# A change to a kernel

A Trainium2 kernel in raw Bass. Each change is traced through the code before it is run; then its result is given, and at the end why.

## The inputs

From the reference program:

~~~python
D_MODEL = 1024
BATCH = 1
SEQ = 256
DEPTH = 1
N_Q_HEADS = 8
N_KV_HEADS = 2
HEAD_DIM = 64
WINDOW = 128
ATTN_BLOCK = WINDOW
ROPE_THETA = 10000.0
MLSTM_HEADS = 4
MLSTM_HEAD_DIM = 128
MLSTM_CHUNK = 64
CONV_WIDTH = 4
D_FF = -(-8 * D_MODEL // (3 * 256)) * 256
NORM_EPS = 1e-6
ATTN_Q_WIDTH = N_Q_HEADS * HEAD_DIM
ATTN_KV_WIDTH = N_KV_HEADS * HEAD_DIM
MLSTM_WIDTH = MLSTM_HEADS * MLSTM_HEAD_DIM
IN_SPLIT_SIZES = (ATTN_Q_WIDTH, ATTN_KV_WIDTH, ATTN_KV_WIDTH,
                  MLSTM_WIDTH, MLSTM_WIDTH, MLSTM_WIDTH, MLSTM_WIDTH,
                  MLSTM_HEADS, MLSTM_HEADS, D_MODEL, D_MODEL)
IN_WIDTH = sum(IN_SPLIT_SIZES)
MIX_A = D_MODEL // 2
MIX_B = D_MODEL - MIX_A
CHUNK = 128
A_GROUPS = 4
A_GROUP_DIM = MIX_A // A_GROUPS
B_HEAD_DIM = 64
B_HEADS = MIX_B // B_HEAD_DIM
LORA_W = 64
LORA_A = 64
LORA_G = 160
RWKV_COLS = 3 * MIX_B + LORA_W + LORA_A + LORA_G
IN_COLS = 2 * MIX_A + RWKV_COLS
ALPHA = (2 * DEPTH) ** 0.25
BETA = (8 * DEPTH) ** -0.25
def setup_inputs(seed=0):
    out = dict(first_inputs(seed))
    for name, value in second_inputs(seed + 1).items():
        if name != "x":
            out[name + "_2"] = value
    return out
def setup_inputs(seed=0):
    import zlib
    import numpy as np
    out = dict(_drawn_inputs(seed))
    spreads = {}
    factors = {'conv_b': 8.0,
     'attn_sinks': 8.0,
     'mlstm_norm_w': 3.187,
     'g_post_ffn': 2.826,
     'emb_ln_b_2': 2.793,
     'b_ada_2': 4.908,
     'sg_ln_g_2': 29.749,
     'sg_ln_b_2': 64.0,
     'b_s_2': 6.971,
     'w_up_2': 8.0,
     'a0_2': 8.0,
     'a_up_2': 2.899,
     'k_k_2': 23.105,
     'k_a_2': 7.474,
     'r_k_2': 2.978,
     'lnx_g_2': 27.967,
     'lnx_b_2': 64.0,
     'ln1_b_2': 2.819,
     'ln2_b_2': 2.906}
    for name, (base, spread) in spreads.items():
        noise = np.random.default_rng([zlib.crc32(name.encode()), seed]).standard_normal(out[name].shape)
        drawn = base * np.exp(spread * noise) if base else spread * noise
        out[name] = __import__('jax').numpy.asarray(drawn.astype(out[name].dtype))
    for name, factor in factors.items():
        out[name] = (out[name] * factor).astype(out[name].dtype)
    return out
~~~

## The kernel

This version passes the check below. Parts that the changes do not touch are left out, as marked.

~~~python
import math
import numpy as np
import concourse.bass as bass
from concourse import mybir
from contextlib import ExitStack
S = 256
D = 1024
P = 128
MT = S // P
KT = D // P
FF = 2816
FT = FF // P
# ... lines 13 to 106 left out
def build(nc, A, out):
    fp = mybir.dt.float32
# ... lines 109 to 112 left out
    with ctx:
        sems = {}
        def sem(name):
            if name not in sems:
                sems[name] = ctx.enter_context(nc.semaphore(name))
            return sems[name]
# ... lines 119 to 125 left out
        ARENA = 20592
# ... lines 127 to 140 left out
        acc = sb("acc", [P, D])
        xt = sb("xt", [P, MT, D])
        xn = sb("xn", [P, MT * D])
        bc = sb("bc", [P, 4, D])
        bcs = sb("bcs", [P, 3, 512])
        bsm = sb("bsm", [P, 16])
        gg = sb("gg", [P, D])
        cst = sb("cst", [P, CONST_N])
        v1, n1 = first_rows(ROWS1)
        v2, n2 = first_rows(ROWS2)
        v1T = sb("v1T", [P, n1])
# ... lines 152 to 156 left out
        st = sb("st", [P, 256])
# ... lines 158 to 162 left out
        ident = C("ident")
# ... lines 164 to 180 left out
        yah, yal = rounded("yah", ARENA, [4, S]), rounded("yal", ARENA + 1024, [4, S])
# ... lines 182 to 186 left out
        sm1 = xn[:, :].rearrange("p (h n) -> p h n", h=8)
# ... lines 188 to 191 left out
        rows = xn[:, :].rearrange("p (r n) -> p r n", r=8)
# ... lines 193 to 219 left out
        gK = xn[:, :].rearrange("p (q w n) -> p q w n", q=16, w=2)
# ... lines 221 to 239 left out
        gv = xn[:, 0:1024].rearrange("p (m n) -> p m n", m=MT)
        gu = xn[:, 1024:2048].rearrange("p (m n) -> p m n", m=MT)
        bank = [ctx.enter_context(nc.psum_tensor(f"bank{i}", [P, 512], fp)) for i in range(8)]
# ... lines 243 to 246 left out
        IN1 = {"o_if": (2304, 520), "qm": (768, 512), "km": (1280, 512), "vm": (1792, 512), "qa": (0, 512),
               "kva": (512, 256), "g0": (2824, 512), "g1": (3336, 512), "g2": (3848, 512), "g3": (4360, 512)}
        IN2 = {"pu": (0, 512), "pv": (512, 512), "r": (1024, 512), "k": (1536, 512), "v": (2048, 512),
               "lora": (2560, 288)}
        def sources(name):
            if name in IN1 or name in IN2:
                w, (c0, n) = (A["w_in"], IN1[name]) if name in IN1 else (A["w_in_2"], IN2[name])
                nk = {"kva": 4, "o_if": 1}.get(name, 2)
# ... lines 255 to 278 left out
        place, order, split_n, pairs = {}, [], 0, 0
        total = [0] * RAW
        def with_piece(name):
            at = ITEMS.index(name) + 1
# ... lines 283 to 285 left out
        for name in ITEMS:
# ... lines 287 to 297 left out
            if with_piece(name):
# ... lines 299 to 301 left out
                if name == "wo0":
# ... lines 303 to 314 left out
        ready = [("dve", b + 1) for b in range(len(order))]
        of_split = {o[6]: b for b, o in enumerate(order) if o[6] is not None}
        HELD = HL + 2
        def weight_place(g):
# ... lines 319 to 327 stand in the diff
            return hx[:, 4:8, :].rearrange("p t n -> p (t n)") if d == 1 else acc[:, :]
        def turn_banks(u):
            p = place["lora"][0] % 2
            return [bank[i] for i in ((2 * p, 2 * p + 1, 2 - 2 * p, 3 - 2 * p) if u == 2 else (4, 5, 6, 7))]
        block = ctx.enter_context(nc.Block())
        def prepare_on(eng, me, name, part=slice(None)):
            for b in sorted(at_block[name] + at_block.get(with_piece(name), []))[part]:
# ... lines 335 to 338 left out
                if g is not None:
                    eng.wait_ge(sem("hi_ready"), g + 1)
                    hi, lo = weight_place(g)
                    eng.tensor_tensor(lo[:, 0:nk * width], raw[:, b % RAW, 0:nk * width],
                                      hi[:, 0:nk * width].bitcast(fp), ALU.subtract)\
# ... lines 344 to 350 left out
                if k == 0:
# ... lines 352 to 355 left out
                    if d > 1 and d != 4:
                        eng.wait_ge(sem("piece_done"), d)
# ... lines 358 to 384 left out
        def _(pool):
# ... lines 386 to 395 left out
            def gate_bias(d):
# ... lines 397 to 399 left out
                else:
                    pool.wait_ge(sem("piece_done"), d)
                pool.memset(part_acc(d), 0.0).then_inc(sem("pads"), 1)
                pool.wait_ge(sem("pads"), 8 + GATES.index(d))
                pool.wait_ge(sem("spreads"), 16 * (BIAS_AT[d] - 1))
                pool.dma_start(part_acc(d)[0:1, :], A[("b_ada", "b_ada_2")[i]][0:1, c0:c0 + D]).then_inc(sem("spreads"), 16)
            pool.wait_ge(sem("piece_done"), 2)
# ... lines 407 to 432 left out
            for l in range(1, 5):
                if l > 2:
                    pool.wait_ge(sem("inv_done"), INV_DONE[f"x{l - 2}h1"])
                pool.tensor_tensor(inv[3 + l % 2], gB[:, :, 0, :],
                                   C(f"o{2 << l}").unsqueeze(1).to_broadcast([P, 16, L]), ALU.mult)\
# ... lines 438 to 456 left out
        def _(act):
            chain = [0]
            def step(ins):
                chain[0] += 1
                ins.then_inc(sem("act_chain"), 1)
                act.wait_ge(sem("act_chain"), chain[0])
            def item(name):
                pair, _, z = place[name]
                act.wait_ge(sem("blocks_done"), z)
                return bank[2 * (pair % 2)], bank[2 * (pair % 2) + 1]
            def freed(name, ins):
                ins.then_inc(sem(f"pair{place[name][0] % 2}_free"), 1)
# ... lines 469 to 481 left out
            vectors(0, ROWS1, v1)
            def split(name, part=slice(None)):
                for b in at_block[name][part]:
# ... lines 485 to 492 left out
            def scale_h(u):
                g = gain[:, u, :]
                sh = modT[:, u // 2, (24 if u % 2 else 0):(32 if u % 2 else 8)]
                for half in range(2):
                    act.wait_ge(sem("gain_ready"), u + 2 if u else half + 1)
                    act.wait_ge(sem("hx_turned"), 4 * u + 2 * half + 1)
                    for k in (4 * half, 4 * half + 2):
                        act.activation(hx[:, k, :], turn_banks(u)[2 * half][:, 128 * (k % 4):128 * (k % 4) + 256],
                                       ACT.Identity, bias=sh[:, k:k + 1], scale=g[:, k:k + 1])\
                           .then_inc(sem("hx_even"), 1)
                    for n in (2 * half, 2 * half + 1):
                        act.wait_ge(sem("hx_even"), 4 * u + n + 1)
                        act.wait_ge(sem("hx_odd"), 4 * u + n + 1)
                        act.activation(hh[:, 2 * n:2 * n + 2, :], hx[:, 2 * n:2 * n + 2, :], ACT.Copy)\
                           .then_inc(sem("hh_ready"), 1)
# ... lines 508 to 513 left out
            for m in range(MT):
                act.activation(xn[:, m * D:(m + 1) * D], xt[:, m, :], ACT.Square,
# ... lines 516 to 519 left out
            for m in range(MT):
                act.activation(xn[:, m * D:(m + 1) * D], xt[:, m, :], ACT.Copy, scale=st[:, 4 + m:5 + m])\
                   .then_inc(sem("xn_ready"), 1)
            split("o_if", slice(0, 4))
            scale_h(0)
# ... lines 525 to 551 left out
            r_i, r_f, r_l = rows[0:4, 0, :], rows[0:4, 1, :], rows[0:4, 2, :]
# ... lines 553 to 575 left out
            act.activation(rows[0:4, 4, :], rows[0:4, 4, :], ACT.Exp).then_inc(sem("rows_exp"), 1)
            act.activation(rows[0:4, 5, :], rows[0:4, 5, :], ACT.Exp).then_inc(sem("rows_exp"), 1)
            act.activation(rows[0:4, 6, :], rows[0:4, 6, :], ACT.Exp, scale=-1.0).then_inc(sem("rows_exp"), 1)
            act.activation(rows[0:4, 2, 16:20], rows[0:4, 2, 16:20], ACT.Exp).then_inc(sem("rows_exp"), 1)
            split("kva")
# ... lines 581 to 591 left out
            kva_ = item("kva")
# ... lines 593 to 595 left out
            freed("kva", act.activation(va[:, 1, :], kva_[1][:, 128:256], ACT.Copy))
# ... lines 597 to 623 left out
            def take_intra(m, at):
                for h2 in range(2):
                    act.wait_ge(sem("intra_done"), 2 * m + h2 + 1)
                    act.activation(intra[:, m, 2 * h2:2 * h2 + 2, :],
                                   bank[at + h2][:, 0:258].rearrange("p (h n) -> p h n", h=2),
                                   ACT.Copy).then_inc(sem("intra_ready"), 1)
# ... lines 630 to 632 left out
            take_intra(0, 6)
            split("ba0", slice(1, 2))
            take_turned(4, 6)
            split("ba1", slice(0, 1))
            branch_gates(3)
            split("ba1", slice(1, 2))
            def normalise(m):
                q = slice(112 + 4 * m, 116 + 4 * m)
                act.wait_ge(sem("hvar_ready"), 2 * m + 1)
                act.activation(st[:, q], st[:, q], ACT.Sqrt).then_inc(sem("hstd_ready"), 1)
                act.wait_ge(sem("hvar_ready"), 2 * m + 2)
                for h in range(HM):
                    n = 4 * m + h
# ... lines 646 to 658 stand in the diff
            for m in range(MT):
                act.wait_ge(sem("ym_turned"), m + 1)
                act.activation(ymh[:, :, m * P:(m + 1) * P], bank[6 + m][:, :].rearrange("p (i n) -> p i n", i=4),
                               ACT.Copy).then_inc(sem("ymh_ready"), 1)
            split("bm1")
            split("wo0", slice(0, 2))
            for n in range(2):
# ... lines 666 to 668 left out
                split("wo0", slice(2 + n, 3 + n))
            split("wo1")
# ... lines 671 to 687 left out
            w0 = item("wo0")
            for m in range(MT):
                square(w0[m], 120 + 2 * m)
            w1 = bank[2 * (place["wo1"][0] % 2):2 * (place["wo1"][0] % 2) + 2]
            for m in range(MT):
                if m == 0:
                    act.wait_ge(sem("rows_done"), 1)
                else:
                    item("wo1")
                square(w1[m], 121 + 2 * m)
                post_std(0, m)
                split("ff0", slice(2 * m, 2 * m + 1))
                act.wait_ge(sem("x_added"), m + 1)
                act.activation(xn[:, m * D:(m + 1) * D], xt[:, m, :], ACT.Square, scale=1 / 32,
# ... lines 702 to 705 left out
                split("ff0", slice(2 * m + 1, 2 * m + 2))
            scale_h(1)
# ... lines 708 to 736 left out
            scale_h(2)
# ... lines 738 to 862 left out
            scale_h(3)
# ... lines 864 to 869 left out
        def _(dve):
            chain = [0]
            def step(ins):
                chain[0] += 1
                ins.then_inc(sem("dve_chain"), 1)
                dve.wait_ge(sem("dve_chain"), chain[0])
            def item(name):
                pair, _, z = place[name]
                dve.wait_ge(sem("blocks_done"), z)
                return bank[2 * (pair % 2)], bank[2 * (pair % 2) + 1]
            def freed(name, ins):
                ins.then_inc(sem(f"pair{place[name][0] % 2}_free"), 1)
            def bcast(ap, n):
                return ap.unsqueeze(len(ap.shape)).to_broadcast(list(ap.shape) + [n])
            def prepare(name, part=slice(None)):
                prepare_on(dve, "dve", name, part)
# ... lines 886 to 888 left out
            def rms_rows(n):
                dve.wait_ge(sem("squares"), 2 * n + 2)
                step(TS(st[:, 2:4], st[:, 0:2], 1.0 / D, EPS, ALU.mult, ALU.add))
                step(dve.reciprocal(st[:, 2:4], st[:, 2:4]))
                dve.nop().then_inc(sem("var_ready"), 1)
            def pair_wait(name):
# ... lines 895 to 901 stand in the diff
                        dst, src = gg[:, 512 * h:512 * h + 512], bank[at + h][:, :]
                        ins = dve.tensor_copy(dst, src) if gpost is None else \
                            TT(dst, src, gpost[:, 512 * h:512 * h + 512], ALU.mult)
                        if h == 0:
                            step(ins)
                elif d == 1:
                    t = slice(c0 // P + 4, c0 // P + 8)
                    ins = TT(modT[:, i, t], bank[3][:, 0:4], bmod[:, i, t], ALU.add)
                else:
# ... lines 911 to 917 stand in the diff
                step(TS(gain[:, u, k0:k1], sc, 1.0, None, ALU.add))
                if b is not None:
                    sh = modT[:, i, c0 - 8:c0]
                    step(TT(st[:, 228:236], b, gain[:, u, :], ALU.mult))
                    step(TT(sh, sh, st[:, 228:236], ALU.add))
                if g is not None:
                    step(TT(gain[:, u, k0:k1], gain[:, u, k0:k1], g[:, k0:k1], ALU.mult))
                dve.nop().then_inc(sem("gain_ready"), 1)
            def column(name):
                return v2T[:, v2[name][0]:v2[name][1]]
            def scale_h(u, between=None, first_half=None):
                sh = modT[:, u // 2, (24 if u % 2 else 0):(32 if u % 2 else 8)]
                for half in range(2):
                    dve.wait_ge(sem("hx_turned"), 4 * u + 2 * half + 2)
                    for k in (4 * half + 1, 4 * half + 3):
                        TS(hx[:, k, :], turn_banks(u)[2 * half + 1][:, 128 * (k % 4 - 1):128 * (k % 4 - 1) + 256],
                           gain[:, u, k:k + 1], sh[:, k:k + 1], ALU.mult, ALU.add).then_inc(sem("hx_odd"), 1)
                    if between and half == 0:
                        between()
                    for n in (2 * half, 2 * half + 1):
                        t = slice(2 * n, 2 * n + 2)
                        dve.wait_ge(sem("hx_odd"), 4 * u + n + 1)
                        dve.wait_ge(sem("hh_ready"), 4 * u + n + 1)
                        TT(hl[:, t, :], hx[:, t, :], hh[:, t, :].bitcast(fp), ALU.subtract)\
                            .then_inc(sem("h_ready"), 1)
                    if first_half and half == 0:
                        first_half()
# ... lines 945 to 949 left out
            step(dve.tensor_copy(v1T[:, :], bank[2][:, 0:n1]))
            step(dve.tensor_copy(bmod[:, 0, :], bank[2][:, P:P + 48]))
            collect_part(0)
            prepare("c3")
            prepare("o_if", slice(0, 2))
            g_pre = v1T[:, v1["g_pre_mix"][0]:v1["g_pre_mix"][1]]
            dve.wait_ge(sem("half_done"), 1)
            step(TT(modT[:, 0, 8:12], bank[1][:, 0:4], bmod[:, 0, 8:12], ALU.add))
            gains(0, g_pre, 0, 4)
            def second_half():
                collect_part(1)
                gains(0, g_pre, 4, 8)
            scale_h(0, second_half)
# ... lines 963 to 973 left out
            dve.wait_ge(sem("dve_chain"), chain[0])
# ... lines 975 to 977 left out
            step(TS(red, red, ROUND, None, ALU.subtract))
# ... lines 979 to 988 left out
            dve.wait_ge(sem(f"pair{place['o_if'][0] % 2}_free"), place["o_if"][0] // 2 + 1)
# ... lines 990 to 992 left out
            for t in range(8):
# ... lines 994 to 1000 left out
                else:
                    dve.wait_ge(sem(f"pair{place[name][0] % 2}_free"), place[name][0] // 2 + 1)
                w = lambda j: v1T[:, v1["conv_w"][0] + 8 * j + t:v1["conv_w"][0] + 8 * j + t + 1]
                cb = v1T[:, v1["conv_b"][0] + t:v1["conv_b"][0] + t + 1]
# ... lines 1005 to 1009 left out
            def row(i):
                return rows[0:4, i, :]
            def chunked(i):
                return rows[0:4, i, :].rearrange("p (c n) -> p c n", c=NCH)
# ... lines 1014 to 1018 left out
            step(STT(row(1), row(1), 0.0, row(2), ALU.min, ALU.subtract))
            step(dve.tensor_tensor_scan(row(3), resets[0:4, 0, :], row(1), 0.0, ALU.mult, ALU.add))
            step(TT(row(0), row(0), row(3), ALU.subtract))
            prepare("qa", slice(0, 1))
            step(dve.tensor_tensor_scan(row(6), resets[0:4, 1, :], row(0), 0.0, ALU.add, ALU.max))
            bl = rows[0:4, 2, 0:4]
            amax, mnew, mprev, dcy = (rows[0:4, 2, 4 * i:4 * i + 4] for i in range(1, 5))
# ... lines 1026 to 1032 left out
            step(TT(dcy, dcy, mnew, ALU.subtract))
            prepare("qa", slice(1, 2))
            step(TT(chunked(4), chunked(4), bcast(mnew, L), ALU.subtract))
# ... lines 1036 to 1038 left out
            step(TT(row(5), row(5), row(6), ALU.subtract))
            step(TT(row(7), row(3), row(6), ALU.subtract))
            dve.nop().then_inc(sem("rows_ready"), 1)
            prepare("qa", slice(2, 4))
            prepare("kva", slice(0, 5))
            def rotate_q(m):
# ... lines 1045 to 1047 left out
                cos = cossin[:, m, 1, :].unsqueeze(1).to_broadcast([P, 8, 32])
                sin = cossin[:, m, 0, :].unsqueeze(1).to_broadcast([P, 8, 32])
# ... lines 1050 to 1055 left out
                for g in range(HG):
                    step(TT(q4[:, g, :, 0, :], fa[:, g, :, 0, :], fb[:, g, :, 1, :], ALU.subtract))
                    step(TT(q4[:, g, :, 1, :], fa[:, g, :, 1, :], fb[:, g, :, 0, :], ALU.add))
                dve.nop().then_inc(sem("qr_ready"), 1)
            def rotate_k(m):
# ... lines 1061 to 1064 left out
                cos = cossin[:, m, 1, :].unsqueeze(1).to_broadcast([P, HG, 32])
                sin = cossin[:, m, 0, :].unsqueeze(1).to_broadcast([P, HG, 32])
                for f in range(2):
                    step(TT(fa[:, :, f, :], v[:, :, f, :], cos, ALU.mult))
                    step(TT(fb[:, :, f, :], v[:, :, f, :], sin, ALU.mult))
                step(TT(k4[:, :, 0, :], fa[:, :, 0, :], fb[:, :, 1, :], ALU.subtract))
                step(TT(k4[:, :, 1, :], fa[:, :, 1, :], fb[:, :, 0, :], ALU.add))
# ... lines 1072 to 1078 stand in the diff
                    step(TT(wT[:, 2 * h2 + h, :, :],
                            bank[4 + h2][:, 256 * h:256 * h + 256].rearrange("p (m n) -> p m n", m=MT),
# ... lines 1081 to 1086 stand in the diff
            rotate_q(0)
            prepare("g1", slice(1, 5))
            pair_wait("qa")
            rotate_q(1)
# ... lines 1091 to 1102 left out
            def masked_scores(m, sm, hb, n):
                mask = C("attn")[:, 256 - n:256]
                for b in range(HQ // hb):
                    dve.wait_ge(sem("s_done"), (0 if m == 0 else 2) + b + 1)
                    bk = bank[6 + b if m == 0 else 2 + b]
                    TT(sm[:, hb * b:hb * b + hb, :], bk[:, :].rearrange("p (h n) -> p h n", h=hb),
                       mask.unsqueeze(1).to_broadcast([P, hb, n]), ALU.add).then_inc(sem("s_masked"), 1)
            def score_max(m, sm):
# ... lines 1111 to 1114 left out
                step(TT(st[:, 48 + 8 * m:56 + 8 * m], sink, mx, ALU.subtract))
# ... lines 1116 to 1123 left out
            collect_part(2)
            prepare("g3", slice(0, 1))
            dve.wait_ge(sem("wT_ready"), 8)
            for h2 in range(2):
                dve.wait_ge(sem("ms_done"), h2 + 1)
                TT(sw[:, 2 * h2:2 * h2 + 2, :, :],
                   bank[6 + h2][:, :].rearrange("p (h m n) -> p h m n", h=2, m=MT),
                   wT[:, 2 * h2:2 * h2 + 2, :, :], ALU.mult).then_inc(sem("sw_ready"), 1)
            def take_kv(c):
                for h2 in range(2):
                    dve.wait_ge(sem("kv_done"), 2 * c + h2 + 1)
                    for h in range(2 * h2, 2 * h2 + 2):
                        src = bank[(4, 6, 6)[c] + h2][:, 129 * (h % 2):129 * (h % 2) + 129]
# ... lines 1137 to 1156 left out
            def take_inter(m):
                for h2 in range(2):
                    dve.wait_ge(sem("inter_done"), 2 * m + h2 + 1)
                    dve.wait_ge(sem("intra_ready"), 2 * m + h2 + 1)
                    for h in range(2 * h2, 2 * h2 + 2):
                        ins = STT(intra[:, m, h, :], bank[6 + h2][:, 129 * (h % 2):129 * (h % 2) + 129],
                                  st[:, 64 + 16 * m + 8 + h:64 + 16 * m + 9 + h], intra[:, m, h, :],
                                  ALU.mult, ALU.add)
                        if h % 2:
                            ins.then_inc(sem("inter_used"), 1)
                        else:
                            step(ins)
# ... lines 1169 to 1193 left out
                         ALU.mult, ALU.mult))
                dve.nop().then_inc(sem("hvar_ready"), 1)
            def weigh_y(m):
# ... lines 1197 to 1218 stand in the diff
            head_shift(1)
            prepare("bm0", slice(0, 1))
            dve.wait_ge(sem("gT_ready"), 4)
            for n in range(4):
                dve.wait_ge(sem(f"pair{place[f'g{n}'][0] % 2}_free"), place[f"g{n}"][0] // 2 + 1)
            def by_gate(name, at):
# ... lines 1225 to 1227 left out
                dve.nop().then_inc(sem(f"pair{place[name][0] % 2}_free"), 1)
            weigh_y(1)
            by_gate("ba0", 0)
            for m in range(MT):
                t = slice(m * P, (m + 1) * P)
                dve.wait_ge(sem("ymh_ready"), m + 1)
                TT(yml[:, :, t], bank[6 + m][:, :].rearrange("p (i n) -> p i n", i=4), ymh[:, :, t].bitcast(fp),
                   ALU.subtract).then_inc(sem("ym_split"), 1)
# ... lines 1236 to 1240 left out
            def branch_low(n):
                t = slice(4 * n, 4 * n + 4)
                dve.wait_ge(sem("mgh_ready"), n + 1)
                TT(merged[1][:, t, :], gT[:, t, :], merged[0][:, t, :].bitcast(fp), ALU.subtract)\
                    .then_inc(sem("merged_ready"), 1)
            by_gate("ba1", 4)
            prepare("bm1")
            prepare("wo0", slice(0, 1))
            by_gate("bm0", 8)
            branch_sum(0)
            prepare("wo0", slice(1, 2))
            branch_low(0)
            prepare("wo0", slice(2, 3))
            by_gate("bm1", 12)
            branch_sum(1)
            prepare("wo0", slice(3, 4))
# ... lines 1257 to 1260 left out
            def weighed(m, h, src):
                c = slice(512 * h, 512 * h + 512)
                step(TT(xn[:, D * m + 512 * h:D * m + 512 * h + 512], src[:, :], gg[:, c], ALU.mult))
# ... lines 1264 to 1266 left out
            def add_rows(m):
                step(STT(xt[:, m, :], xn[:, D * m:D * m + D], st[:, 124 + m:125 + m], xt[:, m, :], ALU.mult, ALU.add))
            prepare("wo0", slice(4, 8))
            prepare("wo1")
            dve.wait_ge(sem("spreads"), 7 * 16)
            collect_part(4, bc[:, 0, :])
            w0 = item("wo0")
# ... lines 1274 to 1277 left out
            dve.nop().then_inc(sem(f"pair{place['wo0'][0] % 2}_free"), 1)
            w1 = bank[2 * (place["wo1"][0] % 2):2 * (place["wo1"][0] % 2) + 2]
            for m in range(MT):
                dve.wait_ge(sem("post_squares"), 3 + m)
                weighed(m, 1, w1[m])
                post_rstd(0, m)
                if m:
# ... lines 1285 to 1297 stand in the diff
            prepare("ff0", slice(3, 4))
            def feed_forward(letter, down, n, gpost):
                names = ITEMS
                for j in range(FT // 2):
                    name = f"{letter}{j}"
                    at = names.index(name) + 1
# ... lines 1304 to 1314 left out
                    dve.nop().then_inc(sem(f"pair{place[name][0] % 2}_free"), 1)
                    dve.wait_ge(sem("ffh_ready"), q + 1)
                    t = slice(2 * j, 2 * j + 2)
                    TT(ffl[:, t, :], ffp[:, j % 2, :].rearrange("p (t n) -> p t n", t=2), ffh[:, t, :].bitcast(fp),
                       ALU.subtract).then_inc(sem("ff_ready"), 1)
                    at = names.index(name) + 1
                    while names[at][0] == "c":
                        d, half = divmod(int(names[at][1:]), 2)
                        if half:
                            collect_part(d, gpost if d in GATES else None)
                        at += 1
                for i in range(2, FT // 2):
                    prepare(f"{down}{i}", slice(0, 1))
                    if n == 0 and i == 2:
                        gains(2, column("emb_ln_g_2"), b=column("emb_ln_b_2"))
                        collect_part(8)
                    elif n == 0 and i == 6:
                        collect_part(9)
                        gains(3, column("ln1_g_2"), b=column("ln1_b_2"))
# ... lines 1334 to 1341 left out
            def ln_rows(n, m):
                dve.wait_ge(sem("ln_std"), 2 * n + m + 1)
                step(dve.reciprocal(st[:, 126 + m:127 + m], st[:, 126 + m:127 + m]))
                TS(xt[:, m, :], xt[:, m, :], lnmv[:, m, 0:1], st[:, 126 + m:127 + m], ALU.subtract, ALU.mult)\
# ... lines 1346 to 1374 left out
            scale_h(2, first_half=lambda: prepare("lora", slice(1, 2)))
# ... lines 1376 to 1407 left out
            step(TT(lw, cum, lw, ALU.subtract))
# ... lines 1409 to 1422 left out
            step(TT(wsT, bank[7][:, :].rearrange("p (g n) -> p g n", g=4),
                    C("ws").unsqueeze(1).to_broadcast([P, 4, P]), ALU.mult))
# ... lines 1425 to 1454 left out
            for m in range(MT):
                step(TS(gv[:, m, :], gv[:, m, :], mv[:, m, 0:1], st[:, 132 + m:133 + m], ALU.subtract, ALU.mult))
# ... lines 1457 to 1471 left out
            def gate_low(m):
                t = slice(m * P, (m + 1) * P)
                dve.wait_ge(sem("gah_ready"), m + 1)
                TT(hl[:, 0:4, t], bank[2 + m][:, :].rearrange("p (i n) -> p i n", i=4),
                   hh[:, 0:4, t].bitcast(fp), ALU.subtract).then_inc(sem("ga_split"), 1)
# ... lines 1477 to 1542 left out
            def take_rows(n, q0, q1):
                dve.wait_ge(sem("rec_done"), REC_DONE[f"rows{n}"])
# ... lines 1545 to 1554 left out
            TT(trans, bank[0][:, :].rearrange("p (q n) -> p q n", q=8),
               C("eye2").unsqueeze(1).to_broadcast([P, 8, L]), ALU.add).then_inc(sem("rec_ready"), 1)
# ... lines 1557 to 1586 left out
            TT(hl[:, 4:8, :], yT, hh[:, 4:8, :].bitcast(fp), ALU.subtract).then_inc(sem("yb_split"), 1)
# ... lines 1588 to 1603 left out
            dve.nop().then_inc(sem(f"pair{place['wo2a'][0] % 2}_free"), 1)
# ... lines 1605 to 1608 left out
            dve.nop().then_inc(sem(f"pair{place['wo3a'][0] % 2}_free"), 1)
# ... lines 1610 to 1612 left out
            scale_h(3, first_half=lambda: prepare("gf0", slice(2, 3)))
# ... lines 1614 to 1617 left out
            def last_rows(m):
                step(STT(xt[:, m, :], xt[:, m, :], lnmv[:, m, 0:1], bc[:, 2, :], ALU.subtract, ALU.mult))
# ... lines 1620 to 1639 left out
        def _(pe):
            mm = nc.tensor.matmul
            tr = nc.tensor.transpose
            def start_item(name):
                pair, _, _ = place[name]
                if pair >= 2:
                    pe.wait_ge(sem(f"pair{pair % 2}_free"), pair // 2)
                return bank[2 * (pair % 2)], bank[2 * (pair % 2) + 1]
# ... lines 1648 to 1654 left out
            def part(d):
                at, used = part_place(d)
                if used:
                    pe.wait_ge(sem("piece_used"), used)
                who, count = ready[at_block[f"c{2 * d + 1}"][-1]]
                pe.wait_ge(sem(f"{who}_blocks"), count)
                if d in GATES:
                    for h in range(2):
                        last = mm(bank[at + h][:, :], C("ones"), part_acc(d)[:, 512 * h:512 * h + 512], start=True, stop=True)
                elif d == 1:
                    for t in range(8):
                        last = mm(bank[(1, 3)[t // 4]][:, t % 4:t % 4 + 1], part_acc(d)[:, t * P:(t + 1) * P],
                                  C("ones")[:, 0:1], start=True, stop=True)
                        if t == 3:
                            last.then_inc(sem("half_done"), 1)
                else:
                    for t in range(8):
                        last = mm(bank[at][:, t:t + 1], acc[:, t * P:(t + 1) * P], C("ones")[:, 0:1],
                                  start=True, stop=True)
                last.then_inc(sem("piece_done"), 1)
# ... lines 1675 to 1692 left out
            def tokens_out(name, n, src, extra=None, half_ready=None, by_halves=False, inside=None):
                banks = start_item(name)
                xh, xl = src
                _, g0, g1 = place[name]
                for g in range(g0, g1):
                    i, nk, wh, wl = weights(g)
                    if half_ready is not None:
                        pe.wait_ge(sem("h_ready"), half_ready + nk * i // 2 + 1)
                    if by_halves:
                        pe.wait_ge(sem("merged_ready"), i // 2 + 1)
                    for dsts, c0, cn in ([([bank[4][:, 0:extra], bank[5][:, 0:extra]], n, extra)] if extra else []) + \
                            [([banks[0][:, 0:n], banks[1][:, 0:n]], 0, n)]:
                        for m in range(MT):
                            t = slice(m * P, (m + 1) * P)
                            for k in range(nk):
                                kk_ = nk * i + k
                                first, end = g == g0 and k == 0, g == g1 - 1 and k == nk - 1
                                c = slice(c0, c0 + cn)
                                mm(dsts[m], xh[:, kk_, t], wh[:, k, c], start=first, stop=False)
                                mm(dsts[m], xh[:, kk_, t], wl[:, k, c], start=False, stop=False)
                                last = mm(dsts[m], xl[:, kk_, t], wh[:, k, c], start=False, stop=end)
                    last.then_inc(sem("blocks_done"), 1)
                    if inside and g - g0 in inside:
                        inside[g - g0]()
            def features_out(name, cols, src, half_ready=None, inside=None):
# ... lines 1718 to 1720 left out
                for g in range(g0, g1):
# ... lines 1722 to 1736 left out
                    if inside and g - g0 in inside:
                        inside[g - g0]()
            def run_on(n, b):
                halves = ident.bitcast(mybir.dt.bfloat16)
                for _ in range(2 * n):
                    mm(bank[b][:, 0:256], halves[:, 0:P], halves[:, 0:256], start=True, stop=True)
            def turn_h(u, src, name, before, after=None, free=None):
                banks = turn_banks(u)
                for m in range(MT):
                    if m and after:
                        run_on(after, free)
                    pe.wait_ge(sem(name), before + m + 1)
                    for n, k in enumerate((0, 2, 1, 3, 4, 6, 5, 7)):
                        last = tr(banks[n // 2][:, 256 * (n % 2) + P * m:256 * (n % 2) + P * m + P],
                                  src(m)[:, k * P:(k + 1) * P], ident)
                        if n % 2 and m == MT - 1:
                            last.then_inc(sem("hx_turned"), 1)
                if after:
                    run_on(5, free)
            four = [0, P, 2 * P, 3 * P]
            modulated = (hh, hl)
            pe.wait_ge(sem("const_in"), 16)
            def turn_vectors(i, b, n):
                tr(b[:, 0:n], vraw[i][0:n, :], ident[0:n, 0:n]).then_inc(sem("vec_turned"), 1)
                tr(b[:, P:P + 48], braw[i][0:48, :], ident[0:48, 0:48]).then_inc(sem("vec_turned"), 1)
            pe.wait_ge(sem("vectors_in"), 16 * (len(ROWS1) + 1))
            turn_vectors(0, bank[2], n1)
            turn_h(0, lambda m: xn[:, m * D:(m + 1) * D], "xn_ready", 0)
            part(0)
            run_on(22, 3)
            part(1)
            pe.wait_ge(sem("piece_used"), 1)
            run_on(9, 0)
            tokens_out("o_if", 260, modulated, extra=260, half_ready=0)
            features_out("qm", four, modulated)
            features_out("km", four, modulated)
            pe.wait_ge(sem("if_ready"), 2)
            for w in range(2):
                for m in range(MT):
                    last = tr(bank[7][0:4, 256 * w + P * m:256 * w + P * m + P],
                              st[:, 240 + 8 * m + 4 * w:244 + 8 * m + 4 * w], ident)
# ... lines 1778 to 1780 left out
            tokens_out("vm", 512, modulated)
            features_out("g0", four, modulated)
            tokens_out("qa", 512, modulated)
# ... lines 1784 to 1800 stand in the diff
            for m in range(MT):
                for i in range(4):
                    last = tr(bank[6 + m][:, i * P:(i + 1) * P], qr[:, m, i * P:(i + 1) * P], ident)
                last.then_inc(sem("qr_turned"), 1)
            pe.wait_ge(sem("qr_ready"), 4)
            pe.wait_ge(sem(f"pair{place['kva'][0] % 2}_free"), place["kva"][0] // 2 + 1)
            for m in range(MT):
                last = tr(bank[0][:, m * P:(m + 1) * P], kr[:, m, :], ident)
            last.then_inc(sem("qr_turned"), 1)
            pe.wait_ge(sem("k_scaled"), 1)
            for m in range(MT):
                for h in range(HM):
                    last = tr(bank[4 + m][:, h * P:(h + 1) * P], qk[:, 4 + h, m * P:(m + 1) * P], ident)
# ... lines 1814 to 1825 left out
            pe.wait_ge(sem(f"pair{place['g1'][0] % 2}_free"), place["g1"][0] // 2 + 1)
# ... lines 1827 to 1832 left out
            features_out("g2", four, modulated)
            pe.wait_ge(sem("s_masked"), 6)
            part(2)
            for h2 in range(2):
                for h in range(2):
                    for m in range(MT):
                        t = slice(m * P, (m + 1) * P)
                        last = mm(bank[6 + h2][:, 256 * h + P * m:256 * h + P * m + P], qk[:, 4 + 2 * h2 + h, t],
                                  qk[:, 2 * h2 + h, t], start=True, stop=True)
                last.then_inc(sem("ms_done"), 1)
            def chunk_kv(c, at):
                rows_ = slice(L * (c % 2), L * (c % 2) + L)
                for h2 in range(2):
                    for h in range(2 * h2, 2 * h2 + 2):
                        last = mm(bank[at + h2][:, 129 * (h % 2):129 * (h % 2) + 129],
# ... lines 1848 to 1850 left out
            pe.wait_ge(sem(f"pair{place['vm'][0] % 2}_free"), place["vm"][0] // 2 + 1)
# ... lines 1852 to 1854 left out
            def turn_scores(n0, n1):
                for n in range(n0, n1):
                    m = 0 if n < 2 else 1
                    pe.wait_ge(sem("exp_ready"), 9 * m + 9)
                    if n == 0:
                        pe.wait_ge(sem(f"pair{place['g2'][0] % 2}_free"), place["g2"][0] // 2 + 1)
# ... lines 1861 to 1864 left out
                    for q in range(4):
# ... lines 1866 to 1870 left out
                        last = tr(bank[TURNED[n]][:, q * P:(q + 1) * P], src, ident)
                    last.then_inc(sem("p_turned"), 1)
            def intra_part(m, at):
                for h2 in range(2):
                    for h in range(2 * h2, 2 * h2 + 2):
                        last = mm(bank[at + h2][:, 129 * (h % 2):129 * (h % 2) + 129], sw[:, h, m, :],
                                  vaug[:, m, h, :], start=True, stop=True)
                    last.then_inc(sem("intra_done"), 1)
            def inter_part(m):
                for h2 in range(2):
                    if m:
                        pe.wait_ge(sem("inter_used"), h2 + 1)
                    for h in range(2 * h2, 2 * h2 + 2):
                        for half in range(2):
                            c = 2 * m + half
                            last = mm(bank[6 + h2][L * half:L * half + L, 129 * (h % 2):129 * (h % 2) + 129],
                                      qk[:, h, c * L:(c + 1) * L], cstate[:, c, h, :], start=True, stop=True)
                    last.then_inc(sem("inter_done"), 1)
            def between(i):
# ... lines 1890 to 1893 left out
                if i == 1:
                    pe.wait_ge(sem("state_ready"), 4)
                    intra_part(0, 6)
# ... lines 1897 to 1901 left out
            pe.wait_ge(sem("piece_used"), 3)
            features_out("g3", four, modulated, inside={i: (lambda i=i: between(i)) for i in range(3)})
# ... lines 1904 to 1906 left out
                g = h // 4
                last = mm(bank[0][:, 64 * h:64 * h + 64], pT[:, h, :], va[:, 0, 64 * g:64 * g + 64],
                          start=True, stop=True)
# ... lines 1910 to 1916 stand in the diff
                    last = mm(bank[1][:, 64 * h:64 * h + 64], pT[:, 8 + 2 * h + kb, :], va[:, kb, 64 * g:64 * g + 64],
                              start=(kb == 0), stop=(kb == 1))
            last.then_inc(sem("o_done"), 1)
            def turn_ya(m):
                pe.wait_ge(sem("ya_ready"), m + 1)
                for i in range(4):
                    last = tr(bank[2 + m][:, i * P:(i + 1) * P], ya[:, m, i * P:(i + 1) * P], ident)
# ... lines 1924 to 1933 stand in the diff
                pe.wait_ge(sem("inter_used"), 4)
                for m in range(MT):
                    pe.wait_ge(sem("ym_ready"), m + 1)
                    for i in range(4):
                        last = tr(bank[6 + m][:, i * P:(i + 1) * P], ym[:, m, i * P:(i + 1) * P], ident)
                    last.then_inc(sem("ym_turned"), 1)
            features_out("ba1", four, (yah, yal), inside={0: turn_ym})
            pe.wait_ge(sem("ym_split"), 2)
            features_out("bm0", four, (ymh, yml))
            features_out("bm1", four, (ymh, yml))
# ... lines 1944 to 1950 stand in the diff
                    name = f"{letter}{j}"
                    features_out(name, four, modulated, half_ready=4 + 8 * n if j == 0 else None)
                    nxt = names[names.index(name) + 1]
                    if nxt[0] == "c" and int(nxt[1:]) % 2:
                        part(int(nxt[1:]) // 2)
                pe.wait_ge(sem("piece_used"), 12 if n else 8)
# ... lines 1957 to 1964 left out
                for t in range(FT - held):
# ... lines 1966 to 1970 left out
                    if n == 0 and t in (3, 11):
                        part(8 if t == 3 else 9)
# ... lines 1973 to 1982 left out
            turn_h(2, lambda m: xt[:, m, :], "xhat_ready", 0, 16, 4)
            features_out("lora", [0, P, 288 - P], modulated, half_ready=8)
            features_out("k", four, modulated)
# ... lines 1986 to 1998 left out
            def head_spread(s):
                for j in range(4):
                    for g in range(2):
                        last = mm(bank[4 + j // 2][L * g:L * g + L, 256 * (j % 2):256 * (j % 2) + 256],
                                  ident[0:8, 2 * j + g:2 * j + g + 1].to_broadcast([8, L]), nrm[0:8, :],
# ... lines 2004 to 2010 left out
            features_out("r", four, modulated, inside={1: kk_lengths})
            pe.wait_ge(sem("ws_in"), 16)
            for g in range(4):
                last = tr(bank[7][:, g * P:(g + 1) * P], wsr[:, g, :], ident)
# ... lines 2015 to 2018 left out
            features_out("v", four, modulated, inside={0: kk_over_tokens})
# ... lines 2020 to 2027 left out
            tokens_out("pv", 512, modulated)
            def spatial_gate(m):
                if m == 0:
                    pe.wait_ge(sem(f"pair{place['pv'][0] % 2}_free"), place["pv"][0] // 2 + 1)
# ... lines 2032 to 2036 left out
            tokens_out("pu", 512, modulated, inside={2: lambda: spatial_gate(0), 3: lambda: spatial_gate(1)})
# ... lines 2038 to 2057 left out
            def turn_ga(m):
                pe.wait_ge(sem("ga_ready"), m + 1)
                for i in range(4):
                    last = tr(bank[2 + m][:, i * P:(i + 1) * P], gu[:, m, i * P:(i + 1) * P], ident)
# ... lines 2062 to 2077 left out
            pe.wait_ge(sem(f"pair{place['pu'][0] % 2}_free"), place["pu"][0] // 2 + 1)
# ... lines 2079 to 2201 left out
            def first_half(x, n):
# ... lines 2203 to 2261 left out
~~~

## The check

Each version is built for the chip and then run in the instruction-level simulator with its race detector on. The run must end, and the outputs must be finite and agree with the reference within bounds. A version can fail by a data race, a semaphore race, a deadlock, NaN or inf, wrong values, a read of memory that it has not written, or a refusal by the build. The simulator fills memory that was never written with NaN and refuses most reads of bytes that still belong to an earlier tile.

## Change 1, to the kernel above

~~~diff
--- before.py
+++ after.py
@@ -319,9 +319,10 @@
             j = g - (split_n - 2)
             return (whl[:, j], wll[:, j]) if j >= 0 else (whi[:, g % HL], wlo[:, g % HL])
         def part_place(d):
-            return {0: (0, 0), 1: (1, 0), 2: (2, 0), 3: (4, 0), 4: (6, 0), 5: (4, 0), 6: (4, 6), 7: (4, 7),
+            return {0: (0, 0), 1: (1, 0), 2: (2, 0), 3: (2 * (place["wo0"][0] % 2), 0), 4: (6, 0), 5: (4, 0), 6: (4, 6), 7: (4, 7),
                     8: (2, 8), 9: (2, 9), 10: (6, 0), 11: (4, 0)}[d]
         TURNED = (0, 1, 4, 5, 0, 1)
+        PART_ORDER = (0, 1, 2, 4, 3, 5, 6, 7, 8, 9, 10, 11)
         def part_acc(d):
             if d == 4:
                 return region(ARENA - 1024, 1024)
@@ -646,13 +647,12 @@
                     ins = act.activation(intra[:, m, h, 0:128], intra[:, m, h, 0:128], ACT.Identity,
                                          bias=st[:, 168 + n:169 + n], scale=st[:, 112 + n:113 + n])
                 ins.then_inc(sem("hstd_ready"), 1)
-            normalise(0)
+            take_intra(1, 4)
             for i in range(MT):
                 act.wait_ge(sem("ya_turned"), i + 1)
                 act.activation(yah[:, :, i * P:(i + 1) * P], bank[2 + i][:, :].rearrange("p (i n) -> p i n", i=4),
                                ACT.Copy).then_inc(sem("yah_ready"), 1)
-                if i == 0:
-                    take_intra(1, 4)
+            normalise(0)
             split("bm0", slice(0, 1))
             normalise(1)
             split("bm0", slice(1, 2))
@@ -895,7 +895,8 @@
                 dve.wait_ge(sem(f"pair{place[name][0] % 2}_free"), place[name][0] // 2 + 1)
             def collect_part(d, gpost=None):
                 i, c0 = PARTS[d]
-                dve.wait_ge(sem("piece_done"), d + 1)
+                n = PART_ORDER.index(d) + 1
+                dve.wait_ge(sem("piece_done"), n)
                 at, _ = part_place(d)
                 if d in GATES:
                     for h in range(2):
@@ -911,7 +912,7 @@
                     t = slice(c0 // P, c0 // P + 8)
                     ins = TT(modT[:, i, t], bank[at][:, 0:8], bmod[:, i, t], ALU.add)
                 ins.then_inc(sem("piece_used"), 1)
-                dve.wait_ge(sem("piece_used"), d + 1)
+                dve.wait_ge(sem("piece_used"), n)
             def gains(u, g, k0=0, k1=8, b=None):
                 i, c0 = u // 2, (32 if u % 2 else 8)
                 sc = modT[:, i, c0 + k0:c0 + k1]
@@ -1072,7 +1073,6 @@
                 dve.nop().then_inc(sem("qr_ready"), 1)
             dve.wait_ge(sem("cols_turned"), 1)
             step(dve.tensor_copy(st[:, 64:96], bank[7][:, 0:32]))
-            step(dve.tensor_copy(st[:, 96:112], bank[7][:, 32:48]))
             for h2 in range(2):
                 dve.wait_ge(sem("bm_spread"), h2 + 1)
                 for h in range(2):
@@ -1081,6 +1081,8 @@
                             C("chunk_t").unsqueeze(1).to_broadcast([P, MT, P]), ALU.add))
             dve.nop().then_inc(sem("arg_ready"), 1)
             prepare("kva", slice(5, 6))
+            dve.wait_ge(sem("decay_spread"), 1)
+            step(dve.tensor_copy(st[:, 96:112], bank[6][:, 32:48]))
             prepare("g1", slice(0, 1))
             dve.wait_ge(sem("cossin_ready"), 1)
             dve.wait_ge(sem("qa_out"), 1)
@@ -1197,22 +1199,22 @@
                 dve.wait_ge(sem("hstd_ready"), 2 * m + 2)
                 TT(ym[:, m, :].rearrange("p (h n) -> p h n", h=HM), intra[:, m, :, 0:128],
                    osig[:, m, :].rearrange("p (h n) -> p h n", h=HM), ALU.mult).then_inc(sem("ym_ready"), 1)
+            def split_ya(m):
+                t = slice(m * P, (m + 1) * P)
+                dve.wait_ge(sem("yah_ready"), m + 1)
+                TT(yal[:, :, t], bank[2 + m][:, :].rearrange("p (i n) -> p i n", i=4),
+                   yah[:, :, t].bitcast(fp), ALU.subtract).then_inc(sem("ya_split"), 1)
             take_inter(0)
-            collect_part(3)
-            prepare("ba1", slice(0, 1))
             divided(0)
             head_stats(0)
             head_var(0)
             divided(1)
+            split_ya(0)
+            prepare("ba1", slice(0, 1))
+            split_ya(1)
             head_shift(0)
+            take_inter(1)
             prepare("ba1", slice(1, 2))
-            gains(1, v1T[:, v1["g_pre_ffn"][0]:v1["g_pre_ffn"][1]])
-            for m in range(MT):
-                t = slice(m * P, (m + 1) * P)
-                dve.wait_ge(sem("yah_ready"), m + 1)
-                TT(yal[:, :, t], bank[2 + m][:, :].rearrange("p (i n) -> p i n", i=4),
-                   yah[:, :, t].bitcast(fp), ALU.subtract).then_inc(sem("ya_split"), 1)
-            take_inter(1)
             head_stats(1)
             head_var(1)
             weigh_y(0)
@@ -1285,13 +1287,17 @@
                     dve.nop().then_inc(sem(f"pair{place['wo1'][0] % 2}_free"), 1)
                 add_rows(m)
                 dve.nop().then_inc(sem("x_added"), 1)
-                prepare("ff0", slice(m, m + 1))
+                if m:
+                    collect_part(3)
+                    gains(1, v1T[:, v1["g_pre_ffn"][0]:v1["g_pre_ffn"][1]])
+                else:
+                    prepare("ff0", slice(0, 1))
                 dve.wait_ge(sem("x_std"), m + 1)
                 step(dve.reciprocal(st[:, 4 + m:5 + m], st[:, 4 + m:5 + m]))
                 TS(xn[:, m * D:(m + 1) * D], xt[:, m, :], st[:, 4 + m:5 + m], None, ALU.mult)\
                     .then_inc(sem("xn_ready"), 1)
-            prepare("ff0", slice(2, 3))
-            scale_h(1)
+            prepare("ff0", slice(1, 2))
+            scale_h(1, first_half=lambda: prepare("ff0", slice(2, 3)))
             for at, name in ((0, "mu_shift_2"), (15, "k_a_2")):
                 a, z = v2[name]
                 step(TS(v2c[:, at:at + z - a], v2T[:, a:z], -1.0, 1.0, ALU.mult, ALU.add))
@@ -1784,17 +1790,21 @@
             pe.wait_ge(sem("rows_exp"), 4)
             for m in range(MT):
                 for q, r in enumerate((0, 4, 5, 6)):
-                    tr(bank[7][:, 16 * m + 4 * q:16 * m + 4 * q + 4], rows[0:4, r, m * P:(m + 1) * P], ident[0:4, 0:4])
+                    last = tr(bank[7][:, 16 * m + 4 * q:16 * m + 4 * q + 4], rows[0:4, r, m * P:(m + 1) * P],
+                              ident[0:4, 0:4])
+            last.then_inc(sem("cols_turned"), 1)
+            def spread_rows():
+                for h2 in range(2):
+                    for h in range(2):
+                        last = mm(bank[4 + h2][:, 256 * h:256 * h + 256],
+                                  ident[0:4, 2 * h2 + h:2 * h2 + h + 1].to_broadcast([4, P]), rows[0:4, 7, :],
+                                  start=True, stop=True)
+                    last.then_inc(sem("bm_spread"), 1)
+            tokens_out("kva", 256, modulated, inside={0: spread_rows})
             for h in range(HM):
-                last = mm(bank[7][:, 32 + 4 * h:36 + 4 * h], ident[0:4, h:h + 1].to_broadcast([4, P]), rows[0:4, 2, 16:20],
+                last = mm(bank[6][:, 32 + 4 * h:36 + 4 * h], ident[0:4, h:h + 1].to_broadcast([4, P]), rows[0:4, 2, 16:20],
                           start=True, stop=True)
-            last.then_inc(sem("cols_turned"), 1)
-            for h2 in range(2):
-                for h in range(2):
-                    last = mm(bank[4 + h2][:, 256 * h:256 * h + 256], ident[0:4, 2 * h2 + h:2 * h2 + h + 1].to_broadcast([4, P]),
-                              rows[0:4, 7, :], start=True, stop=True)
-                last.then_inc(sem("bm_spread"), 1)
-            tokens_out("kva", 256, modulated)
+            last.then_inc(sem("decay_spread"), 1)
             features_out("g1", four, modulated)
             pe.wait_ge(sem("arg_ready"), 1)
             pe.wait_ge(sem("qr_ready"), 2)
@@ -1910,7 +1920,7 @@
             last.then_inc(sem("o_done"), 1)
             pe.wait_ge(sem("state_ready"), 6)
             inter_part(0)
-            part(3)
+            intra_part(1, 4)
             for h in range(HQ):
                 g = h // 4
                 for kb in range(2):
@@ -1924,10 +1934,8 @@
                 last.then_inc(sem("ya_turned"), 1)
             pe.wait_ge(sem(f"pair{place['g3'][0] % 2}_free"), place["g3"][0] // 2 + 1)
             turn_ya(0)
-            pe.wait_ge(sem("piece_used"), 4)
-            intra_part(1, 4)
+            inter_part(1)
             turn_ya(1)
-            inter_part(1)
             pe.wait_ge(sem("ya_split"), 2)
             features_out("ba0", four, (yah, yal))
             def turn_ym():
@@ -1944,7 +1952,9 @@
             tokens_out("wo0", 512, merged, by_halves=True)
             part(4)
             rows_out("wo1", merged)
-            turn_h(1, lambda m: xn[:, m * D:(m + 1) * D], "xn_ready", 2, 18, 2 * (place["wo1"][0] % 2))
+            pe.wait_ge(sem(f"pair{place['wo0'][0] % 2}_free"), place["wo0"][0] // 2 + 1)
+            part(3)
+            turn_h(1, lambda m: xn[:, m * D:(m + 1) * D], "xn_ready", 2, 13, 2 * (place["wo1"][0] % 2))
             def feed_forward(letter, down, n):
                 names = ITEMS
                 for j in range(FT // 2):
~~~

### Trace

1. Hunks in order.
- `part_place`: part 3 moves from bank 4 to bank `2 * (place["wo0"][0] % 2)`. New tuple `PART_ORDER` places 4 before 3.
- ACT: `take_intra(1, 4)` moves ahead of the `yah` copies, and `normalise(0)` behind them.
- `collect_part`: waits on `piece_done` and `piece_used` take n from `PART_ORDER`.
- DVE: the copy of `st[:, 96:112]` now reads bank 6, after the new semaphore `decay_spread`.
- DVE: `split_ya`, `head_shift(0)`, `take_inter(1)` and `prepare("ba1")` are reordered. `collect_part(3)` and `gains(1)` leave this place.
- DVE: `collect_part(3)` and `gains(1)` enter the m=1 trip of the wo1 loop. The ff0 prepares are redistributed.
- PE: `cols_turned` comes after the transposes. `spread_rows` runs inside kva, and the decay products go to bank 6 after kva.
- PE: `intra_part(1, 4)` takes the place of `part(3)`. `inter_part(1)` precedes `turn_ya(1)`, and a `piece_used` 4 wait goes.
- PE: `part(3)` follows `rows_out("wo1")` behind a wait on wo0's pair. `run_on` drops from 18 to 13.

2. Part counts. PE issues 0, 1, 2, 4, 3, then 5 onward, so `piece_done` reads 3 after part 2, 4 after part 4 and 5 after part 3. DVE collects part 4 with n=4 (`collect_part(4, bc[:, 0, :])`), then part 3 with n=5, then part 5 with n=6. Both orders match. Later thresholds (`8: (2, 8)`, and `piece_used` 8 or 12) count totals and are unchanged.

3. Could the delayed part 3 lose its accumulator? It stays in `acc` until `part(3)` runs. Part 4 has its own `region(ARENA - 1024, 1024)` and is exempt (`d != 4`). Part 5's first block waits for `piece_done` 5, and 5 now means that part 3 has been read. Part 3's own first block waits for 3, which parts 0 to 2 supply. The printed gate path `pool.wait_ge(sem("piece_done"), d)` gives 5 for d=5 as well. The branch above it (lines 397 to 399) is left out; the verdict does not guess at it.

4. Part 3's bank. wo0 left results there, and PE waits for the pair's free count `place["wo0"][0] // 2 + 1`. DVE increments it with the nop after the w0 reads. ACT's `square(w0[m], ...)` also reads these banks. The lines that tie DVE's w0 reads to those squares (1274 to 1277) are left out. The printed w1 analogue waits `post_squares` 3 + m, so counts 1 and 2 belong to w0.

5. ff0 is two pairs after wo0 and so shares part 3's bank. Its `start_item` count is already satisfied by the same nop. Can ff0 overwrite part 3 before DVE collects it? `features_out` is called with `half_ready=4`, which is an `h_ready` count. `h_ready` for u=1 comes from DVE's `scale_h(1)`, behind `collect_part(3)` and its `piece_used` wait in DVE order. The bank is read first.

6. Deadlock around `part(3)`. PE needs the wo0 free nop, which DVE issues before the loop with no need of part 3. ACT's `scale_h(1)` waits for `gain_ready` 3: gains(0) gives two increments, gains(1) the third. DVE reaches gains(1) after `add_rows(1)`, ahead of its `x_std` 2 wait. ACT reaches `x_std` after `x_added`, which DVE increments before collecting. `turn_h(1)` uses banks 4 to 7, and part 4 in banks 6 and 7 was collected before w0. Its `run_on` writes the first wo1 bank only after `xn_ready` 3, when `weighed(0, 1, w1[0])` has read it; w1[1] lies in the other bank. This chain has no cycle.

7. ff0 prepares. The slices run 0:1, 1:2, 2:3 and 3:4, once each and in order, so `dve_blocks` still counts in block order. Slice 2:3 in `first_half` needs `hi_ready` from ACT. ACT splits all four ff0 blocks before its own `scale_h(1)`. If ff0 carries a part 5 piece, the wait for `piece_done` 5 is met by PE without DVE beyond the w0 nop.

8. `intra_part(1, 4)` writes banks 4 and 5 earlier. The removed `part(3)` touched only bank 4, so bank 5 needs its own check. `TURNED` puts score turns 2 and 3 in banks 4 and 5. The following loop reads `pT[:, 8 + 2 * h + kb, :]`, which covers turns 2 to 5, with no wait printed between `o_done` and that loop except `state_ready` 6. Any wait for those copies must therefore stand earlier on PE, in left-out lines, and the copies are what empty banks 4 and 5. chunk 0's state is taken before `state_ready` 6.

9. ACT's `take_intra(1, 4)` waits for `intra_done` 3 and 4, which PE issues after inter_part(0). ACT and PE do not block each other here. `inter_part(1)` waits for `inter_used` 1 and 2 from `take_inter(0)`, the first DVE step. `take_inter(1)` needs `inter_done` 3, 4 and `intra_ready` 3, 4, and both producers stand ahead of anything DVE has yet to give.

10. DVE trip: take_inter(0), divided(0), head_stats(0), head_var(0), divided(1), then `split_ya(0)`, which waits for `yah_ready` 1. That needs PE `turn_ya(0)` on `ya_ready` 1. `split_ya(1)` needs `turn_ya(1)` after `inter_part(1)`, already enabled. `head_shift(0)` then needs ACT's first sqrt in `normalise(0)`, which follows both `yah` copies; those copies do not wait for `hvar_ready`. `normalise(0)`'s second wait gets the nop of `head_shift(0)`. `prepare("ba1", slice(0, 1))` has its ACT split issued before `take_intra(1, 4)`. This sequence advances on all three engines.

11. Banks in that stretch: ACT and DVE work on 2 + m, PE may write bank 3 while DVE reads bank 2, and `yah_ready` puts ACT's read of a bank before DVE's. The PSUM page makes bank and quadrant the unit of collision, and different banks are free.

12. The removed `piece_used` 4 wait protected bank 4 from intra over part 3. Part 3 no longer uses bank 4, so nothing is exposed.

13. kva hunk. DVE copies bank 7 columns 0:32 after `cols_turned`, which is on the last transpose. The Trainium skill's tensor page states that matmuls complete in program order, so one increment covers all eight. Is there a cycle in putting `spread_rows` inside kva? DVE needs `bm_spread` 2, which follows kva block 0. DVE prepared kva blocks by `prepare("kva", slice(0, 5))` earlier, and ACT's `split("kva")` follows `rows_exp` directly. The remaining slice 5:6 runs before the `decay_spread` wait. kva's start also needs the previous owner of its pair freed; ACT's lines 581 to 591 that may do so are left out.

14. Bank 6 columns 32:48. Earlier contents came from `turn_h(0)`, emptied before `h_ready` allowed the last blocks of o_if. The next writer is the qr transposes behind `qr_ready` 2, and DVE's copy precedes `rotate_q(0)`. DVE's read waits for `decay_spread`, on the last of four matmuls. No collision appears.

15. Source rows for the moved matmuls: `rows[0:4, 2, 16:20]` and row 7 lie in `xn`. `sm1`, also in `xn`, is written after `s_done`, which PE issues later. `st[:, 96:112]` is written later than `arg_ready`; a reader on another engine that relied on `arg_ready` alone would be a race, but its consumers are in left-out lines. Operands are as before, only the PSUM bank differs.

16. Weighing. The counts, bank reuse and cross-engine order close on printed lines. The riskiest new access is part 3 written into wo0's bank, closed by PE's wait on that pair's free count and by ff0's `h_ready` gate. The residue is unseen waits: lines 397 to 399, 581 to 591, and the spreads order. The forecast is that the version passes.

Verdict before the run: it passes the check (chance of passing: 82 in 100).

### Result

The version passed the check. It also gave the right result on a Trainium2 chip.

## Why change 1 passed

A near version failed with a data race:

~~~text
PsumBankConflict: PSUM bank conflict (core 0): PE WRITE(bank7) and the earlier DVE READ(bank7) both use PSUM bank 7, partitions 0-31, and nothing orders them: the earlier instruction is DVE instruction #139 and engine PE is only synchronized with DVE instructions through #136.
Prior Instruction I-2386 : DVE TensorCopy wait:S[cols_turned]>=1 out=[dt.float32@st_set+64:[[256, 128], [1, 32]]] in=[dt.float32@bank7_set:[[512, 128], [1, 32]]]  update:S[dve_chain]++1
[cut]
~~~

From that version to this one:

~~~diff
--- before.py
+++ after.py
@@ -1083,5 +1083,5 @@
             prepare("kva", slice(5, 6))
             dve.wait_ge(sem("decay_spread"), 1)
-            step(dve.tensor_copy(st[:, 96:112], bank[7][:, 32:48]))
+            step(dve.tensor_copy(st[:, 96:112], bank[6][:, 32:48]))
             prepare("g1", slice(0, 1))
             dve.wait_ge(sem("cossin_ready"), 1)
@@ -1803,5 +1803,5 @@
             tokens_out("kva", 256, modulated, inside={0: spread_rows})
             for h in range(HM):
-                last = mm(bank[7][:, 32 + 4 * h:36 + 4 * h], ident[0:4, h:h + 1].to_broadcast([4, P]), rows[0:4, 2, 16:20],
+                last = mm(bank[6][:, 32 + 4 * h:36 + 4 * h], ident[0:4, h:h + 1].to_broadcast([4, P]), rows[0:4, 2, 16:20],
                           start=True, stop=True)
             last.then_inc(sem("decay_spread"), 1)
~~~

The easiest place to break was the PSUM bank of the four decay products. They now follow `tokens_out("kva", 256, modulated, inside={0: spread_rows})`, while `cols_turned` is raised on the last transpose into bank 7. So DVE's `step(dve.tensor_copy(st[:, 64:96], bank[7][:, 0:32]))` may still be reading bank 7 when PE issues those products.

In the near version they wrote `bank[7][:, 32 + 4 * h:36 + 4 * h]`. Its message names that pair: a PE write and DVE TensorCopy I-2386, reading columns 0 to 31 after `cols_turned`, with PE synchronized only through DVE #136 and the read at #139. The columns are disjoint, but the message counts bank 7, partitions 0-31. The PSUM page gives the same rule: collisions go by bank and 32-partition quadrant, not by address.

Here the products write `bank[6][:, 32 + 4 * h:36 + 4 * h]`, which that copy does not touch. DVE reads bank 6 only after `dve.wait_ge(sem("decay_spread"), 1)`, raised on the last product. Matmuls complete in program order, as the tensor page states. PE's next printed writes to banks 6 and 7, the `qr` transposes, come after its `arg_ready` and `qr_ready` waits; DVE's copy of `st[:, 64:96]` stands before its `arg_ready` nop, and its bank 6 copy before `rotate_q(0)`.

The trace in hindsight. The forecast was right. Steps 13 and 14 decide it, but neither asks whether PE could write bank 7 beside DVE's copy of columns 0:32; "No collision appears" is right for bank 6 without naming that risk. Step 16 calls part 3's bank the riskiest; the near run shows it was the decay bank.

Step 14's "kva itself uses a bank below 4" undercounts: `item` returns two banks, both below 4. Step 8 is right that only the `state_ready` 6 wait is printed between `o_done` and the loop; the order of the copies stays on left-out lines.

Steps 3, 4, 8, 13 and 15 rest partly on left-out lines. The pass settles those doubts for the simulator's checks, and the chip result was right.

To carry over. When a PE write is moved past the semaphore increment that releases a reader on another engine, check whether that reader may still be in the same PSUM bank and quadrant, even at disjoint columns.
